# Two-layer encoder with gated feed-forwards, windowed attention and gated depthwise convolution

A Trainium2 kernel in raw Bass, and a series of changes to it. Each change is traced through the code, then its result is given.

Each of two layers runs a gated feed-forward, a mixing stage of windowed attention with sinks beside a gated depthwise convolution, and a second feed-forward. The sync engine streams weights into a four-slot ring; ScalarE makes a float32r high part and GpSimd the low part, and TensorE multiplies high and low parts in three matmuls into rotating PSUM banks. VectorE scales the banks by `rstd`, applies the convolution taps and updates `x`. Each normalisation passes from a TensorE column sum through ScalarE's square root into `std` and VectorE's reciprocal into `rstd`. Dependencies, including those within one engine, are ordered by counting semaphores, some of which start at a ring or bank depth.

## The inputs

The reference program's inputs, by name, type and shape:

~~~text
x: float32 [1, 512, 1024]
ffn1_norm: float32 [2, 1024]
ffn1_w_gate: float32 [2, 1024, 2816]
ffn1_w_up: float32 [2, 1024, 2816]
ffn1_w_down: float32 [2, 2816, 1024]
mix_norm: float32 [2, 1024]
w_in: float32 [2, 1024, 1792]
conv_w: float32 [2, 31, 512]
conv_b: float32 [2, 512]
conv_ln_g: float32 [2, 512]
conv_ln_b: float32 [2, 512]
attn_sink: float32 [2, 8]
out_norm_conv: float32 [2, 512]
out_norm_attn: float32 [2, 512]
w_out: float32 [2, 1024, 1024]
ffn2_norm: float32 [2, 1024]
ffn2_w_gate: float32 [2, 1024, 2816]
ffn2_w_up: float32 [2, 1024, 2816]
ffn2_w_down: float32 [2, 2816, 1024]
final_norm: float32 [1024]
~~~

## The kernel

This version passes the check below. Parts that the changes do not touch are left out, as marked.

~~~python
import math
from contextlib import ExitStack
import numpy as np
import concourse.bass as bass
from concourse import mybir
P = 128
D_MODEL, SEQ, DEPTH, D_FF = 1024, 512, 2, 2816
D_CONV, CONV_WIDTH, HEAD_DIM = 512, 31, 64
N_Q_HEADS, N_KV_HEADS = 8, 2
GROUP = N_Q_HEADS // N_KV_HEADS
CONV_PAD = CONV_WIDTH // 2
EPS = 1e-6
MASKED = 1e30
ND = D_MODEL // P
NF = D_FF // P
NC = D_CONV // P
NB = SEQ // P
RING = 4
BANKS = 4
DOWN = (6, 6, 5, 5)
assert sum(DOWN) == NF
IN_TILES = ["a0", "g0", "a1", "g1", "k", "v", "q0", "q1", "q2", "q3", "a2", "g2", "a3", "g3"]
IN_SLOTS = [(t,) for t in range(12)] + [(12, 0), (12, 1), (13, 0), (13, 1)]
FFN_SLOTS, MIX_SLOTS = 2 * NF + 4 * ND, 24
LAYER_SLOTS = 2 * FFN_SLOTS + MIX_SLOTS
FFN_TURNS, MIX_TURNS = 2 * NF + ND, 32
LAYER_TURNS = 2 * FFN_TURNS + MIX_TURNS
OUT_A_TURN, OUT_C_TURN = 16, 24
assert LAYER_SLOTS % RING == 0 and LAYER_TURNS % BANKS == 0
STATS = ["ffn1", "mix", "attn", "mean", "var", "conv", "ffn2"]
ROOTS = [s for s in STATS if s != "mean"]
G_MIX, G_FFN2, G_NEXT = 0, 8, 16
CONV_W = 24
CONV_B = CONV_W + NC * CONV_WIDTH
LN_G, LN_B, G_CONV, G_ATTN = CONV_B + 4, CONV_B + 8, CONV_B + 12, CONV_B + 16
SINK = CONV_B + 20
N_PAR = SINK + N_Q_HEADS
ALU = mybir.AluOpType
ACT = mybir.ActivationFunctionType
# ... lines 40 to 42 left out
def keys_of(b):
    first = max(0, b - 1)
    return first, min(NB, b + 2) - first
def slope(kv, c):
    return 2.0 ** (-8.0 * (kv * GROUP + c + 1) / N_Q_HEADS)
def attention_turns():
    turns = [("scores", 0, c) for c in range(GROUP)]
    for g in range(2 * NB):
        for c in range(GROUP):
            if g + 1 < 2 * NB:
                turns.append(("scores", g + 1, c))
            turns.append(("turned", g, c))
    return {use: n for n, use in enumerate(turns)}
ATT = attention_turns()
ATT_BANKS = 3
N_GROUPS = 2 * NB
N_UNITS = N_GROUPS * GROUP
TAP_OPS = CONV_WIDTH + 1
def encoder(nc, xT, first_gain, params, w_gu, w_down, w_in, w_out, out):
    with ExitStack() as ctx:
        def sb(name, shape, dt=F32, stack=ctx):
            return stack.enter_context(nc.sbuf_tensor(name, shape, dt))
        def sem(name):
            return ctx.enter_context(nc.semaphore(name))
        x = sb("x", [P, ND, SEQ])
        xs_hi = sb("xs_hi", [P, ND, SEQ], F32R)
        xs_lo = sb("xs_lo", [P, ND, SEQ], F32R)
        stage = sb("stage", [P, RING, 8 * P])
        w_hi = sb("w_hi", [P, RING, 8 * P], F32R)
# ... lines 72 to 83 left out
        gain0 = sb("gain0", [P, ND])
        par = sb("par", [P, N_PAR])
        neg_sink = sb("neg_sink", [P, N_Q_HEADS])
        neg_max = sb("neg_max", [P, 2, GROUP])
# ... lines 88 to 95 left out
        with ExitStack() as region:
# ... lines 97 to 99 left out
            glu = sb("glu", [P, NC, SEQ + 2 * CONV_PAD], F32, region)
            y_conv = sb("y_conv", [P, NC, SEQ], F32, region)
            odd_taps = sb("odd_taps", [P, SEQ], F32, region)
            q_hi = sb("q_hi", [P, NC, SEQ], F32R, region)
# ... lines 104 to 108 left out
            y_attn = sb("y_attn", [P, NC, SEQ], F32, region)
        y_hi, y_lo = q_hi, q_lo
        with ExitStack() as region:
            result = sb("result", [P, ND, SEQ], F32, region)
            dist_int = sb("dist_int", [P, 3 * P], I32, region)
            dist_neg = sb("dist_neg", [P, 3 * P], F32, region)
        bank = [ctx.enter_context(nc.psum_tensor(f"bank{i}", [P, SEQ], F32)) for i in range(8)]
        att_bank, side_bank = bank[4:7], bank[7]
        landed = [sem(f"landed{i}") for i in range(RING)]
        in_landed = sem("in_landed")
        par_landed = sem("par_landed")
        hi_made = sem("hi_made")
        split = sem("split")
# ... lines 122 to 130 left out
        x_hi_made = sem("x_hi_made")
        x_split = sem("x_split")
        squared = sem("squared")
        sq_added = sem("sq_added")
        stat_made = sem("stat_made")
        std_made = sem("std_made")
        rstd_made = sem("rstd_made")
        consts_v = sem("consts_v")
        consts_p = sem("consts_p")
# ... lines 140 to 170 left out
        def slot_no(l, n):
            return l * LAYER_SLOTS + n
        def turn_no(l, n):
            return l * LAYER_TURNS + n
        def stat_no(l, name):
            return l * len(STATS) + STATS.index(name)
        def root_no(l, name):
            return l * len(ROOTS) + ROOTS.index(name)
        def prep_no(l, which):
            return l * 3 + which
        def chunk(t, m):
            return t[:, m, :] if isinstance(m, int) else t[:, bass.ds(m, 1), :].rearrange("p o n -> p (o n)")
        def column(t, m):
            return t[:, m:m + 1] if isinstance(m, int) else t[:, bass.ds(m, 1)]
        FFNS = [(0, 0, 0, 0, "ffn1"), (FFN_SLOTS + MIX_SLOTS, FFN_TURNS + MIX_TURNS, NF, 2, "ffn2")]
        MIX_S, MIX_T = FFN_SLOTS, FFN_TURNS
        TAPS_PER_TILE, TAPS_PER_GROUP = 5, 8
        block = ctx.enter_context(nc.Block())
        @block.sync
        def _(sp):
            sp.dma_start(gain0[:], first_gain).then_inc(in_landed, 16)
            sp.dma_start(x[:], xT.rearrange("(k p) n -> p k n", p=P)).then_inc(in_landed, 16)
            def load(l, n, r, src, width):
                sp.wait_ge(split, slot_no(l, n) + 1)
                sp.dma_start(stage[:, r, 0:width], src).then_inc(landed[r], 16)
            def ffn_loads(l, which, base):
                with sp.Fori(0, 2 * NF // RING) as i:
                    for j in range(RING):
                        src = w_gu[bass.ds(l, 1), which, bass.ds(i * RING + j, 1)]
                        load(l, base + i * RING + j, j, src.rearrange("o t p n -> p (o t n)"), 8 * P)
                if which == 0:
                    sp.wait_ge(x_split, prep_no(l, 0) * ND + ND)
                    sp.dma_start(par[:], params[bass.ds(l, 1)].rearrange("o p n -> p (o n)")).then_inc(par_landed, 16)
                with sp.Fori(0, ND) as m:
                    at = 0
                    for j, count in enumerate(DOWN):
                        src = w_down[bass.ds(l, 1), which, bass.ds(m, 1), :, at:at + count * P]
                        load(l, base + 2 * NF + m * 4 + j, j, src.rearrange("o t p n -> p (o t n)"), count * P)
                        at += count * P
            with sp.Fori(0, DEPTH) as l:
                ffn_loads(l, 0, 0)
                for s, (t, *half) in enumerate(IN_SLOTS):
                    width = 4 * P if half else 8 * P
                    start = 4 * P * half[0] if half else 0
                    src = w_in[bass.ds(l, 1), t, :, start:start + width].rearrange("o p n -> p (o n)")
                    load(l, MIX_S + s, s % RING, src, width)
                for s in range(8):
                    src = w_out[bass.ds(l, 1), s].rearrange("o p n -> p (o n)")
                    load(l, MIX_S + 16 + s, s % RING, src, 8 * P)
                ffn_loads(l, 1, FFN_SLOTS + MIX_SLOTS)
            out_v = out.rearrange("(k p) n -> p k n", p=P)
            for m in range(ND):
                sp.wait_ge(result_made, m + 1)
                sp.dma_start(out_v[:, m, :], result[:, m, :]).then_inc(stored, 16)
            sp.wait_ge(stored, 16 * ND)
        @block.gpsimd
        def _(pool):
            pool.sem_inc(split, RING)
            nc.gpsimd.iota(dist_int[:], pattern=[[-1, 3 * P]], base=P, channel_multiplier=1).then_inc(consts_p, 1)
            nc.gpsimd.memset(ident[:], 0.0).then_inc(consts_p, 1)
            pool.wait_ge(consts_p, 2)
            nc.gpsimd.affine_select(out=ident[:], in_=ident[:], compare_op=ALU.not_equal, fill=1.0, base=0,
                                    pattern=[[-1, P]], channel_multiplier=1).then_inc(consts_p, 1)
            pool.wait_ge(consts_v, 3)
            nc.gpsimd.affine_select(out=dist[:], in_=dist[:], compare_op=ALU.is_ge, fill=MASKED, base=0,
                                    pattern=[[1, 3 * P]], channel_multiplier=-1).then_inc(consts_p, 1)
            pool.wait_ge(consts_p, 4)
            nc.gpsimd.affine_select(out=dist[:], in_=dist[:], compare_op=ALU.is_ge, fill=MASKED, base=2 * P,
                                    pattern=[[-1, 3 * P]], channel_multiplier=1).then_inc(consts_p, 1)
            def low(l, n, r):
                pool.wait_ge(hi_made, slot_no(l, n) + 1)
                nc.gpsimd.tensor_tensor(w_lo[:, r, :], stage[:, r, :], w_hi[:, r, :].bitcast(F32),
                                        ALU.subtract).then_inc(split, 1)
            def add_square(prep, m, first=False):
                pool.wait_ge(squared, prep * ND + m + 1)
                if not first:
                    pool.wait_ge(sq_added, prep * ND + m)
                nc.gpsimd.tensor_tensor(sq_sum[:], zeros[:] if first else sq_sum[:], sq[:],
                                        ALU.add).then_inc(sq_added, 1)
            def ffn_steps(l, base, next_prep, last):
                with pool.Fori(0, NF // 2) as i:
                    for j in range(4):
                        low(l, base + i * 4 + j + RING, j)
                at = base + 2 * NF
                for j in range(4):
                    low(l, at + RING + j, j)
                add_square(next_prep, 0, first=True)
                with pool.Fori(1, ND - 1) as m:
                    for j in range(4):
                        low(l, at + m * 4 + RING + j, j)
                    add_square(next_prep, m)
                if not last:
                    for j in range(4):
                        low(l, at + ND * 4 + j, j)
                add_square(next_prep, ND - 1)
            pool.wait_ge(small_made, 1)
            for m in range(ND):
                add_square(0, m, first=m == 0)
            with pool.Fori(0, DEPTH) as l:
                for j in range(RING):
                    low(l, j, j)
                ffn_steps(l, 0, prep_no(l, 1), last=False)
                for s in range(16):
                    low(l, MIX_S + s + RING, s % RING)
                for s in range(4):
                    low(l, MIX_S + 16 + s + RING, s % RING)
                    for m in (2 * s, 2 * s + 1):
                        pool.wait_ge(evicted, turn_no(l, MIX_T + OUT_A_TURN + m) + 1 + BANKS)
                        nc.gpsimd.tensor_tensor(x[:, m, :], x[:, m, :], work[:, m % BANKS, :],
                                                ALU.add).then_inc(x_half, 1)
                for s in range(4):
                    low(l, MIX_S + 20 + s + RING, s % RING)
                    for m in (2 * s, 2 * s + 1):
                        add_square(prep_no(l, 2), m, first=m == 0)
                ffn_steps(l, FFN_SLOTS + MIX_SLOTS, prep_no(l, 3), last=True)
        @block.scalar
        def _(act):
            def high(l, n, r, uses):
                act.wait_ge(landed[r], uses * 16 + 16)
                act.wait_ge(used, slot_no(l, n) + 1)
                nc.scalar.activation(w_hi[:, r, :], stage[:, r, :], ACT.Copy).then_inc(hi_made, 1)
            def uses_of(l, n, r):
                return l * (LAYER_SLOTS // RING) + n
            def prepare(prep, m, gain, gain_at, first=False):
                nc.scalar.activation(xs_hi[:, m, :], x[:, m, :], ACT.Copy,
                                     scale=gain[:, gain_at + m:gain_at + m + 1]).then_inc(x_hi_made, 1)
                if not (first and m == 0):
                    act.wait_ge(sq_added, prep * ND + m)
                nc.scalar.activation(sq[:], x[:, m, :], ACT.Square).then_inc(squared, 1)
            def root(l, name, source, count):
                act.wait_ge(stat_made, stat_no(l, name) + 1)
                act.wait_ge(rstd_made, root_no(l, name))
                nc.scalar.activation(std[:], source[:], ACT.Sqrt, bias=eps[:], scale=1.0 / count).then_inc(std_made, 1)
            def ffn_steps(l, base, turns, name, last):
                root(l, name, side_bank, D_MODEL)
                with act.Fori(0, NF // 2) as i:
                    for j in range(2):
                        f = i * 2 + j
                        high(l, base + f * 2 + RING, 2 * j, uses_of(l, base // RING + 1 + i, 0))
                        act.wait_ge(evicted, turn_no(l, turns + f * 2) + 1 + BANKS)
                        nc.scalar.activation(work[:, 2 * j, :], work[:, 2 * j, :], ACT.Silu).then_inc(silu_made, 1)
                        high(l, base + f * 2 + 1 + RING, 2 * j + 1, uses_of(l, base // RING + 1 + i, 0))
                at = base + 2 * NF
                def down(m):
                    for j in range(4):
                        high(l, at + m * 4 + RING + j, j, uses_of(l, at // RING + 1 + m, 0))
                with act.Fori(0, ND - 1) as m:
                    down(m)
                if not last:
                    down(ND - 1)
            act.wait_ge(small_made, 1)
            act.wait_ge(in_landed, 32)
            for m in range(ND):
                prepare(0, m, gain0, 0, first=True)
            with act.Fori(0, DEPTH) as l:
# ... lines 326 to 328 left out
                def mix_high(s):
                    high(l, MIX_S + s + RING, s % RING, uses_of(l, (MIX_S + s) // RING + 1, 0))
                def tile_ready(t):
                    act.wait_ge(evicted, turn_no(l, MIX_T + t) + 1 + BANKS)
                def sigmoid(c, t):
                    tile_ready(t)
                    nc.scalar.activation(work[:, t % BANKS, :], work[:, t % BANKS, :],
                                         ACT.Sigmoid).then_inc(sig_made, 1)
                def exp_scores(g, c):
                    b, kv = divmod(g, 2)
                    n = keys_of(b)[1] * P
                    unit = prob[:, g % 2, c, 0:n]
                    act.wait_ge(att_freed, l * len(ATT) + ATT["scores", g, c] + 1)
                    nc.scalar.activation(unit, unit, ACT.Exp, bias=neg_max[:, g % 2, c:c + 1], scale=-1.0,
                                         accum_out=p_sum[:, g % 2, c:c + 1]).then_inc(exped, 1)
                def exp_sink(g):
                    act.wait_ge(sink_ready, l * N_GROUPS + g + 1)
                    nc.scalar.activation(sink_exp[:, g % 2, :], sink_arg[:, g % 2, :], ACT.Exp).then_inc(sink_exped, 1)
                def normalise(g):
                    act.wait_ge(r_den_made, l * N_GROUPS + g + 1)
                    act.wait_ge(exped, l * N_UNITS + g * GROUP + GROUP)
                    for c in range(GROUP):
                        unit = prob[:, g % 2, c, 0:keys_of(g // 2)[1] * P]
                        nc.scalar.activation(unit, unit, ACT.Copy, scale=r_den[:, g % 2, c:c + 1]).then_inc(normed, 1)
                def turned_high(g, c):
                    n = keys_of(g // 2)[1]
                    act.wait_ge(turned, l * N_UNITS + g * GROUP + c + 1)
                    if g >= 2 and c == 0:
                        act.wait_ge(o_made, l * N_GROUPS + g - 1)
                    src = att_bank[ATT["turned", g, c] % ATT_BANKS][:, 0:n * P].rearrange("p (k q) -> p k q", q=P)
                    nc.scalar.activation(pt_hi[:, g % 2, 0:n, c, :], src, ACT.Copy).then_inc(pt_hi_made, 1)
                root(l, "mix", side_bank, D_MODEL)
                for t in range(10):
# ... lines 362 to 365 left out
                    elif name == "k":
                        tile_ready(t)
                        nc.scalar.activation(k_hi[:], work[:, t % BANKS, :], ACT.Copy).then_inc(qk_hi, 1)
                    elif name[0] == "q":
                        c = int(name[1])
                        tile_ready(t)
                        nc.scalar.activation(q_hi[:, c, :], work[:, t % BANKS, :], ACT.Copy).then_inc(qk_hi, 1)
                        if c == 0:
                            act.wait_ge(v_turned, l + 1)
                            nc.scalar.activation(v_hi[:].rearrange("p b d -> p (b d)"), side_bank[:],
                                                 ACT.Copy).then_inc(v_hi_made, 1)
                for c in range(GROUP):
                    exp_scores(0, c)
# ... lines 379 to 399 left out
                for c in range(NC):
                    if c == 0:
                        act.wait_ge(o_evicted, l * N_GROUPS + N_GROUPS)
                        act.wait_ge(glu_made, l * NC + NC)
                    nc.scalar.activation(xs_hi[:, c, :], y_attn[:, c, :], ACT.Copy,
                                         scale=par[:, G_ATTN + c:G_ATTN + c + 1]).then_inc(y_hi_made, 1)
                    nc.scalar.activation(work[:, c, :], y_attn[:, c, :], ACT.Square).then_inc(y_squared, 1)
                root(l, "attn", side_bank, D_CONV)
                for s in range(16, 20):
                    mix_high(s)
                for c in range(NC):
                    if c == 0:
                        act.wait_ge(x_half, l * ND + ND)
                    act.wait_ge(centred, l * NC + c + 1)
                    nc.scalar.activation(work[:, c, :], y_conv[:, c, :], ACT.Square).then_inc(y_squared, 1)
                root(l, "var", att_bank[2], D_CONV)
                for c in range(NC):
                    act.wait_ge(ln_scaled, l * NC + c + 1)
                    nc.scalar.activation(y_conv[:, c, :], y_conv[:, c, :], ACT.Silu,
                                         bias=par[:, LN_B + c:LN_B + c + 1],
                                         scale=par[:, LN_G + c:LN_G + c + 1]).then_inc(ln_silu, 1)
                    act.wait_ge(ln_silu, l * NC + c + 1)
                    nc.scalar.activation(y_hi[:, c, :], y_conv[:, c, :], ACT.Copy,
                                         scale=par[:, G_CONV + c:G_CONV + c + 1]).then_inc(y_hi_made, 1)
                for c in range(NC):
                    nc.scalar.activation(work[:, c, :], y_conv[:, c, :], ACT.Square).then_inc(y_squared, 1)
                root(l, "conv", side_bank, D_CONV)
                for s in range(20, 24):
                    mix_high(s)
                    for m in (2 * (s - 20), 2 * (s - 20) + 1):
                        act.wait_ge(x_made, l * ND + m + 1)
                        prepare(prep_no(l, 2), m, par, G_FFN2)
                ffn_steps(l, FFN_SLOTS + MIX_SLOTS, FFN_TURNS + MIX_TURNS, "ffn2", last=True)
            root(DEPTH, "ffn1", side_bank, D_MODEL)
        @block.vector
        def _(dve):
            dve.sem_inc(evicted, BANKS)
            nc.vector.memset(ones[:], 1.0).then_inc(consts_v, 1)
            dve.wait_ge(consts_p, 1)
            nc.vector.tensor_copy(dist[:], dist_int[:]).then_inc(consts_v, 1)
            dve.wait_ge(consts_v, 2)
            nc.vector.tensor_scalar(dist_neg[:], dist[:], -1.0, None, ALU.mult)
            nc.vector.memset(eps[:], EPS)
            nc.vector.memset(zeros[:], 0.0)
            for c in range(NC):
                for kv in range(N_KV_HEADS):
                    nc.vector.memset(q_scale[HEAD_DIM * kv:HEAD_DIM * (kv + 1), c:c + 1],
                                     -1.0 / (math.sqrt(HEAD_DIM) * slope(kv, c)))
            dve.drain().then_inc(small_made, 1)
            dve.wait_ge(small_made, 1)
            nc.vector.tensor_tensor(dist[:], dist[:], dist_neg[:], ALU.max).then_inc(consts_v, 1)
            def split_x(prep, m, gain, gain_at):
                dve.wait_ge(x_hi_made, prep * ND + m + 1)
                nc.vector.scalar_tensor_tensor(chunk(xs_lo, m), chunk(x, m), column(gain, gain_at + m),
                                               chunk(xs_hi, m).bitcast(F32), ALU.mult,
                                               ALU.subtract).then_inc(x_split, 1)
            def recip(l, name):
                dve.wait_ge(std_made, root_no(l, name) + 1)
                nc.vector.reciprocal(rstd[:], std[:]).then_inc(rstd_made, 1)
            def rstd_ready(l, name):
                dve.wait_ge(rstd_made, root_no(l, name) + 1)
            def tile_summed(l, slot):
                dve.wait_ge(used, slot_no(l, slot) + 1 + RING)
            def scale_tile(b, w, inc=1):
                nc.vector.tensor_tensor(work[:, w, :], bank[b][:], rstd[:], ALU.mult).then_inc(evicted, inc)
            def own(l, turn):
                dve.wait_ge(evicted, turn_no(l, turn) + 1 + BANKS)
            def ffn_steps(l, base, turns, h_base, prep, name, gain_at):
                recip(l, name)
                with dve.Fori(0, NF // 2) as i:
                    rstd_ready(l, name)
                    for j in range(2):
                        f = i * 2 + j
                        h_no = l * 2 * NF + h_base + f
                        for part in (2 * j, 2 * j + 1):
                            tile_summed(l, base + i * 4 + part)
                            scale_tile(part, part)
                        own(l, turns + f * 2 + 1)
                        dve.wait_ge(silu_made, h_no + 1)
                        nc.vector.tensor_tensor(work[:, 2 * j + 1, :], work[:, 2 * j, :], work[:, 2 * j + 1, :],
                                                ALU.mult).then_inc(h_made, 1)
                        dve.wait_ge(h_made, h_no + 1)
                        nc.vector.tensor_scalar(chunk(h_hi, f), work[:, 2 * j + 1, :], 1.0, None,
                                                ALU.mult).then_inc(h_hi_made, 1)
                        dve.wait_ge(h_hi_made, h_no + 1)
                        nc.vector.tensor_tensor(chunk(h_lo, f), work[:, 2 * j + 1, :], chunk(h_hi, f).bitcast(F32),
                                                ALU.subtract).then_inc(h_split, 1)
                with dve.Fori(0, ND // 4) as i:
                    dve.wait_ge(par_landed, l * 16 + 16)
                    for j in range(4):
                        m = i * 4 + j
                        tile_summed(l, base + 2 * NF + m * 4 + 3)
                        nc.vector.scalar_tensor_tensor(chunk(x, m), bank[j][:], 0.5, chunk(x, m), ALU.mult,
                                                       ALU.add).then_inc(evicted, 1)
                        own(l, turns + 2 * NF + m)
                        nc.vector.tensor_scalar(chunk(xs_hi, m), chunk(x, m), column(par, gain_at + m), None,
                                                ALU.mult).then_inc(x_hi_made, 1)
                        split_x(prep, m, par, gain_at)
                        dve.wait_ge(sq_added, prep * ND + m)
                        nc.vector.tensor_tensor(sq[:], chunk(x, m), chunk(x, m), ALU.mult).then_inc(squared, 1)
            dve.wait_ge(in_landed, 32)
            for m in range(ND):
                split_x(0, m, gain0, 0)
            with dve.Fori(0, DEPTH) as l:
                ffn_steps(l, 0, 0, 0, prep_no(l, 1), "ffn1", G_MIX)
                def turn(t):
                    return MIX_T + t
                def in_summed(t):
                    tile_summed(l, MIX_S + (t if t < 12 else 13 + 2 * (t - 12)))
                def tile(t, inc=1):
                    in_summed(t)
                    scale_tile(t % BANKS, t % BANKS, inc)
                def out_summed(slot, m):
                    if m % 2:
                        tile_summed(l, MIX_S + slot + m // 2)
                    else:
                        dve.wait_ge(half_used, l * ND + (slot - 16) + m // 2 + 1)
                def gate(c):
                    ta, tg = IN_TILES.index(f"a{c}"), IN_TILES.index(f"g{c}")
                    own(l, turn(ta))
                    dve.wait_ge(sig_made, l * NC + c + 1)
                    nc.vector.tensor_tensor(glu[:, c, CONV_PAD:CONV_PAD + SEQ], work[:, ta % BANKS, :],
                                            work[:, tg % BANKS, :], ALU.mult).then_inc(glu_made, 1)
                def taps(first, count):
                    for n in range(first, first + count):
                        c, t = divmod(n, TAP_OPS)
                        if t == 0:
                            dve.wait_ge(glu_made, l * NC + c + 1)
                        if t < CONV_WIDTH:
                            h = glu[:, c, t:t + SEQ]
                            w = par[:, CONV_W + c * CONV_WIDTH + t:CONV_W + c * CONV_WIDTH + t + 1]
                        into = y_conv[:, c, :] if t % 2 == 0 else odd_taps[:]
                        if t >= 2 or (c and t == 1):
                            dve.wait_ge(tapped, l * NC * TAP_OPS + n - (t < CONV_WIDTH))
                        if t == CONV_WIDTH:
                            nc.vector.tensor_tensor(y_conv[:, c, :], y_conv[:, c, :], odd_taps[:],
                                                    ALU.add).then_inc(tapped, 1)
                        elif t == 0:
                            nc.vector.tensor_scalar(into, h, w, par[:, CONV_B + c:CONV_B + c + 1], ALU.mult,
                                                    ALU.add).then_inc(tapped, 1)
                        elif t == 1:
                            nc.vector.tensor_scalar(into, h, w, None, ALU.mult).then_inc(tapped, 1)
                        else:
                            nc.vector.scalar_tensor_tensor(into, h, w, into, ALU.mult, ALU.add).then_inc(tapped, 1)
                def low_qk(t, n, hi, lo):
                    own(l, turn(t))
                    dve.wait_ge(qk_hi, l * (NC + 1) + n + 1)
                    nc.vector.tensor_tensor(lo, work[:, t % BANKS, :], hi.bitcast(F32),
                                            ALU.subtract).then_inc(qk_split, 1)
                def bias_scores(g, c, first_tap):
                    b, kv = divmod(g, 2)
# ... lines 551 to 563 left out
                def sink_args(g):
                    kv = g % 2
                    dve.wait_ge(att_freed, l * len(ATT) + ATT["scores", g, GROUP - 1] + 1)
                    nc.vector.tensor_tensor(sink_arg[:, g % 2, :], neg_max[:, g % 2, :],
                                            par[:, SINK + kv * GROUP:SINK + (kv + 1) * GROUP],
                                            ALU.add).then_inc(sink_ready, 1)
                def denominators(g):
                    dve.wait_ge(sink_exped, l * N_GROUPS + g + 1)
                    dve.wait_ge(exped, l * N_UNITS + g * GROUP + GROUP)
                    nc.vector.tensor_tensor(den[:, g % 2, :], p_sum[:, g % 2, :], sink_exp[:, g % 2, :],
                                            ALU.add).then_inc(den_made, 1)
                    dve.wait_ge(den_made, l * N_GROUPS + g + 1)
                    nc.vector.reciprocal(r_den[:, g % 2, :], den[:, g % 2, :]).then_inc(r_den_made, 1)
                def turned_low(g, c):
                    n = keys_of(g // 2)[1]
                    dve.wait_ge(pt_hi_made, l * N_UNITS + g * GROUP + c + 1)
                    src = att_bank[ATT["turned", g, c] % ATT_BANKS][:, 0:n * P].rearrange("p (k q) -> p k q", q=P)
                    nc.vector.tensor_tensor(pt_lo[:, g % 2, 0:n, c, :], src, pt_hi[:, g % 2, 0:n, c, :].bitcast(F32),
                                            ALU.subtract).then_inc(att_freed, 1)
                def evict_o(g):
                    b, kv = divmod(g, 2)
                    rows = slice(HEAD_DIM * kv, HEAD_DIM * (kv + 1))
                    dve.wait_ge(o_made, l * N_GROUPS + g + 1)
                    nc.vector.tensor_copy(y_attn[rows, :, b * P:(b + 1) * P],
                                          side_bank[rows, :].rearrange("p (c q) -> p c q", q=P)).then_inc(o_evicted, 1)
                nc.vector.memset(glu[:, :, 0:CONV_PAD], 0.0).then_inc(padded, 1)
                nc.vector.memset(glu[:, :, CONV_PAD + SEQ:], 0.0).then_inc(padded, 1)
                nc.vector.tensor_scalar(neg_sink[:], par[:, SINK:SINK + N_Q_HEADS], -1.0, None,
                                        ALU.mult).then_inc(neg_sink_made, 1)
                dve.wait_ge(padded, l * 2 + 2)
                dve.wait_ge(neg_sink_made, l + 1)
# ... lines 595 to 605 left out
                for t in range(4, 10):
                    name = IN_TILES[t]
                    if name[0] == "q":
                        c = int(name[1])
                        in_summed(t)
                        nc.vector.scalar_tensor_tensor(work[:, t % BANKS, :], bank[t % BANKS][:], q_scale[:, c:c + 1],
                                                       rstd[:], ALU.mult, ALU.mult).then_inc(evicted, 1)
                    else:
                        tile(t)
# ... lines 615 to 650 left out
                for c in range(NC):
                    dve.wait_ge(y_hi_made, l * 2 * NC + c + 1)
                    nc.vector.scalar_tensor_tensor(xs_lo[:, c, :], y_attn[:, c, :], par[:, G_ATTN + c:G_ATTN + c + 1],
                                                   xs_hi[:, c, :].bitcast(F32), ALU.mult,
                                                   ALU.subtract).then_inc(y_split, 1)
                taps(done, NC * TAP_OPS - done)
# ... lines 657 to 660 left out
                        dve.wait_ge(x_half, l * ND + m - BANKS + 1)
                    out_summed(16, m)
                    scale_tile(m % BANKS, m % BANKS)
                for c in range(NC):
                    if c == 0:
                        dve.wait_ge(stat_made, stat_no(l, "mean") + 1)
                        dve.wait_ge(tapped, (l * NC + NC) * TAP_OPS)
                    nc.vector.scalar_tensor_tensor(y_conv[:, c, :], side_bank[:], -1.0 / D_CONV, y_conv[:, c, :],
                                                   ALU.mult, ALU.add).then_inc(centred, 1)
                dve.wait_ge(centred, l * NC + NC)
                recip(l, "var")
                rstd_ready(l, "var")
                for c in range(NC):
                    dve.wait_ge(y_squared, l * 3 * NC + NC + c + 1)
                    nc.vector.tensor_tensor(y_conv[:, c, :], y_conv[:, c, :], rstd[:],
                                            ALU.mult).then_inc(ln_scaled, 1)
                for c in range(NC):
                    dve.wait_ge(y_hi_made, l * 2 * NC + NC + c + 1)
                    nc.vector.scalar_tensor_tensor(y_lo[:, c, :], y_conv[:, c, :],
                                                   par[:, G_CONV + c:G_CONV + c + 1],
                                                   y_hi[:, c, :].bitcast(F32), ALU.mult,
                                                   ALU.subtract).then_inc(y_split, 1)
                recip(l, "conv")
                rstd_ready(l, "conv")
                for m in range(ND):
                    out_summed(20, m)
                    scale_tile(m % BANKS, m % BANKS)
                    own(l, turn(OUT_C_TURN + m))
                    nc.vector.tensor_tensor(x[:, m, :], x[:, m, :], work[:, m % BANKS, :],
                                            ALU.add).then_inc(x_made, 1)
                    dve.wait_ge(x_made, l * ND + m + 1)
                    split_x(prep_no(l, 2), m, par, G_FFN2)
                ffn_steps(l, FFN_SLOTS + MIX_SLOTS, FFN_TURNS + MIX_TURNS, NF, prep_no(l, 3), "ffn2", G_NEXT)
            recip(DEPTH, "ffn1")
            rstd_ready(DEPTH, "ffn1")
            for m in range(ND):
                nc.vector.scalar_tensor_tensor(result[:, m, :], x[:, m, :], par[:, G_NEXT + m:G_NEXT + m + 1],
                                               rstd[:], ALU.mult, ALU.mult).then_inc(result_made, 1)
        @block.tensor
        def _(pe):
            pe.sem_inc(used, RING)
            def triple(to, wh, wl, mh, ml, first, last):
                nc.tensor.matmul(to, wh, mh, start=first, stop=False)
                nc.tensor.matmul(to, wh, ml, start=False, stop=False)
                return nc.tensor.matmul(to, wl, mh, start=False, stop=last)
            def weights(r, i):
                at = slice(i * P, (i + 1) * P)
                return w_hi[:, r, at], w_lo[:, r, at]
            def take(l, n):
                pe.wait_ge(split, slot_no(l, n) + 1 + RING)
            def open_bank(l, turn):
                pe.wait_ge(evicted, turn_no(l, turn) + 1)
            def statistic(l, name):
                pe.wait_ge(sq_added, l * 3 * ND + {"ffn1": ND, "mix": 2 * ND, "ffn2": 3 * ND}[name])
                nc.tensor.matmul(side_bank[:], ones[:], sq_sum[:], start=True, stop=True).then_inc(stat_made, 1)
            def statistic_of(l, to, ready, base, chunks):
                for c in range(NC):
                    pe.wait_ge(ready, base + (c + 1))
                    last = nc.tensor.matmul(to, ones[:], chunks[:, c, :], start=c == 0, stop=c == NC - 1)
                last.then_inc(stat_made, 1)
            def model_tile(l, n, r, turn, b, prep=None, part=(0, ND)):
# ... lines 722 to 725 left out
                for k in range(first, end):
                    if prep is not None:
                        pe.wait_ge(x_split, prep * ND + k + 1)
                    last = triple(bank[b][:], *weights(r, k - first), xs_hi[:, k, :], xs_lo[:, k, :], k == 0,
                                  k == ND - 1)
                last.then_inc(used, 1)
            def ffn_steps(l, base, turns, h_base, prep, name):
                for j in range(4):
                    model_tile(l, base + j, j, turns + j, j, prep if j == 0 else None)
                    if j == 0:
                        statistic(l, name)
                with pe.Fori(1, NF // 2) as i:
                    for j in range(4):
                        model_tile(l, base + i * 4 + j, j, turns + i * 4 + j, j)
                with pe.Fori(0, ND // 4) as i:
                    for j in range(4):
                        turn = turns + 2 * NF + i * 4 + j
                        open_bank(l, turn)
                        f = 0
                        for s, count in enumerate(DOWN):
                            take(l, base + 2 * NF + (i * 4 + j) * 4 + s)
                            pe.wait_ge(h_split, l * 2 * NF + h_base + f + count)
                            for k in range(count):
                                last = triple(bank[j][:], *weights(s, k), h_hi[:, f, :], h_lo[:, f, :], f == 0,
                                              f == NF - 1)
                                f += 1
                            last.then_inc(used, 1)
            pe.wait_ge(consts_v, 1)
            pe.wait_ge(consts_p, 3)
            with pe.Fori(0, DEPTH) as l:
                ffn_steps(l, 0, 0, 0, prep_no(l, 0), "ffn1")
                def in_tile(t):
                    if t < 12:
                        model_tile(l, MIX_S + t, t % RING, MIX_T + t, t % BANKS, prep_no(l, 1) if t == 0 else None)
                    else:
                        for half in range(2):
                            s = 12 + 2 * (t - 12) + half
                            model_tile(l, MIX_S + s, s % RING, MIX_T + t, t % BANKS,
                                       part=(4 * half, 4 * half + 4))
# ... lines 765 to 815 left out
                pe.wait_ge(evicted, turn_no(l, MIX_T + IN_TILES.index("v")) + 1 + BANKS)
                pe.wait_ge(std_made, root_no(l, "mix") + 1)
                for b in range(NB):
                    last = nc.tensor.transpose(side_bank[:, b * P:(b + 1) * P],
# ... lines 820 to 836 left out
                def attn_stat():
                    pe.wait_ge(o_evicted, l * N_GROUPS + N_GROUPS)
                    statistic_of(l, side_bank[:], y_squared, l * 3 * NC, work)
                out_tiles(16, OUT_A_TURN, xs_hi, xs_lo, 0, attn_stat)
                pe.wait_ge(std_made, root_no(l, "attn") + 1)
                for c in range(NC):
                    pe.wait_ge(tapped, (l * NC + c + 1) * TAP_OPS)
                    last = nc.tensor.matmul(side_bank[:], ones[:], y_conv[:, c, :], start=c == 0, stop=c == NC - 1)
                last.then_inc(stat_made, 1)
                statistic_of(l, att_bank[2][:], y_squared, l * 3 * NC + NC, work)
                def conv_stat():
                    statistic_of(l, side_bank[:], y_squared, l * 3 * NC + 2 * NC, work)
                out_tiles(20, OUT_C_TURN, y_hi, y_lo, NC, conv_stat)
                ffn_steps(l, FFN_SLOTS + MIX_SLOTS, FFN_TURNS + MIX_TURNS, NF, prep_no(l, 2), "ffn2")
            pe.wait_ge(sq_added, (DEPTH * 3 + 1) * ND)
            nc.tensor.matmul(side_bank[:], ones[:], sq_sum[:], start=True, stop=True).then_inc(stat_made, 1)
def by_partition(v):
    return v.reshape(v.shape[0], -1, P).transpose(0, 2, 1)
def tiles_of(w, n_out):
    *lead, k, n = w.shape
    w = w.reshape(*lead, k // P, P, n // n_out, n_out)
    d = len(lead)
    w = w.transpose(*range(d), d + 2, d + 1, d, d + 3)
    return w.reshape(*lead, n // n_out, P, k // P * n_out)
def heads_paired(v, axis):
    shape = v.shape
    v = v.reshape(*shape[:axis], N_KV_HEADS, GROUP, HEAD_DIM, *shape[axis + 1:])
    return v.swapaxes(axis, axis + 1).reshape(shape)
def kernel(**inputs):
# ... lines 866 to 869 left out
    conv_w = a["conv_w"].transpose(0, 2, 1).reshape(DEPTH, NC, P, CONV_WIDTH).transpose(0, 2, 1, 3)
    params = np.concatenate([
        by_partition(a["mix_norm"]), by_partition(a["ffn2_norm"]), by_partition(next_norm),
        conv_w.reshape(DEPTH, P, NC * CONV_WIDTH), by_partition(a["conv_b"]), by_partition(a["conv_ln_g"]),
# ... lines 874 to 877 left out
    def gate_up(ffn):
        both = np.stack([tiles_of(a[f"{ffn}_w_gate"], P), tiles_of(a[f"{ffn}_w_up"], P)], axis=2)
        return both.reshape(DEPTH, 2 * NF, P, 8 * P)
# ... lines 881 to 901 left out
    args = [nc.dram_tensor(k, v.shape, mybir.dt.from_np(v.dtype), kind="ExternalInput").ap()
            for k, v in arrays.items()]
    out = nc.dram_tensor("out", (D_MODEL, SEQ), F32, kind="ExternalOutput").ap()
# ... lines 905 to 908 left out
~~~

## The check

Each version is built for the chip and then run in the instruction-level simulator with its race detector on. The run must end, and the outputs must be finite and agree with the reference within bounds. A version can fail by a data race (a PSUM bank conflict among them), a semaphore race, a deadlock, NaN or inf, wrong values, a read of memory that it has not written, or a refusal by the build. The simulator fills memory that was never written with NaN and refuses most reads of bytes that still belong to an earlier tile.

## Change 1, to the kernel above

~~~diff
--- before.py
+++ after.py
@@ -209,6 +209,8 @@
                         at += count * P
             with sp.Fori(0, DEPTH) as l:
                 ffn_loads(l, 0, 0)
+                sp.wait_ge(x_split, prep_no(l, 0) * ND + ND)
+                sp.dma_start(par[:], params[bass.ds(l, 1)].rearrange("o p n -> p (o n)")).then_inc(par_landed, 16)
                 for s, (t, *half) in enumerate(IN_SLOTS):
                     width = 4 * P if half else 8 * P
                     start = 4 * P * half[0] if half else 0
~~~

The sync block now issues a second load of the layer's `params` into `par`, with its own increment of `par_landed`, after the first feed-forward's loads. Two things are to be checked: whether a `par_landed` count of `l * 16 + 16` still means that layer `l`'s parameters are in `par`, and whether the second write of `par` is ordered against every engine's reads of it.

`dve.wait_ge(par_landed, l * 16 + 16)` asks for 16 in layer 0 and 32 in layer 1. Each load adds 16 and a layer now issues two, so layer 0 alone brings the count to 32. Layer 1's wait can pass before its own parameters have landed; the count no longer names a layer.

The new load waits for `x_split` at 8 in layer 0, which the eight opening `split_x` operations already gave. Beyond that it follows only the last down load, slot 44 + 31 = 75, which waits for `split` at 76: the initial 4 plus slots 0 to 71. GpSimd makes slots 68 to 71 in its trip `m` = 5, after `add_square` for chunk 4. VectorE is thus known to be past chunk 4's square and no further.

Chunk 5's `split_x` still reads `column(gain, gain_at + m)`, with `par` as its gain, unordered against the DMA's write of `par`. This race falls in layer 0, before the miscount can matter. There both loads bring equal bytes, so the miscount is what could harm a chip.

Verdict: it fails with a data race.

Result: the version failed with a data race.

~~~text
RaceCondition: Single-core race (core 0)
WRITE(par) without proper synchronization with prior op READ(par) which is DVE instruction #156, but this WRITE is only synchronized with DVE instructions through #153. The current op is SDMA packets on HWDGE queue of SP (qSPDynamicHW) engines 0,1,2,3,4,5,6,7,8,9,10,11,12,13,14,15 (#79 on engine 0).
[cut]
~~~

## Change 2, to the kernel above

~~~diff
--- before.py
+++ after.py
@@ -299,7 +299,7 @@
                 nc.scalar.activation(sq[:], x[:, m, :], ACT.Square).then_inc(squared, 1)
             def root(l, name, source, count):
                 act.wait_ge(stat_made, stat_no(l, name) + 1)
-                act.wait_ge(rstd_made, root_no(l, name))
+                act.wait_ge(rstd_made, root_no(l, name) + 1)
                 nc.scalar.activation(std[:], source[:], ACT.Sqrt, bias=eps[:], scale=1.0 / count).then_inc(std_made, 1)
             def ffn_steps(l, base, turns, name, last):
                 root(l, name, side_bank, D_MODEL)
@@ -434,6 +434,7 @@
         @block.vector
         def _(dve):
             dve.sem_inc(evicted, BANKS)
+            dve.sem_inc(rstd_made, 1)
             nc.vector.memset(ones[:], 1.0).then_inc(consts_v, 1)
             dve.wait_ge(consts_p, 1)
             nc.vector.tensor_copy(dist[:], dist_int[:]).then_inc(consts_v, 1)
@@ -457,7 +458,7 @@
                 dve.wait_ge(std_made, root_no(l, name) + 1)
                 nc.vector.reciprocal(rstd[:], std[:]).then_inc(rstd_made, 1)
             def rstd_ready(l, name):
-                dve.wait_ge(rstd_made, root_no(l, name) + 1)
+                dve.wait_ge(rstd_made, root_no(l, name) + 2)
             def tile_summed(l, slot):
                 dve.wait_ge(used, slot_no(l, slot) + 1 + RING)
             def scale_tile(b, w, inc=1):
~~~

The vector block raises `rstd_made` by one at its start, and the waits in `root` and `rstd_ready` each ask for one more. Two things are to be checked: whether each wait on `rstd_made` is met by the same reciprocal as before the offset, and whether the first `root` can pass its raised wait on the initial increment alone.

`rstd_made` now equals one plus the number of completed reciprocals, since `dve.sem_inc(rstd_made, 1)` stands before every `recip` and each reciprocal adds one. `rstd_ready` asks for `root_no(l, name) + 2`, which takes `root_no + 1` reciprocals: for layer 0's `"ffn1"` it asks for 2, the initial one plus the reciprocal just issued. `scale_tile` therefore reads `rstd` after its write. `root` asks for `root_no + 1`, which takes `root_no` reciprocals: for `"mix"` it is 2, so the first reciprocal has read `std` before ScalarE overwrites it. At the end, `root(DEPTH, "ffn1", ...)` asks for 13, which is one plus twelve, and `rstd_ready` for 14.

The first `root` asks for 1. The vector block supplies that without waiting for ScalarE, so the one other wait in `root` is for `stat_made` at 1. No reciprocal has read `std` by then, so nothing needs protecting. The square root raises `std_made` to 1, `recip` passes its own wait, and the chain starts without a circle between the two engines.

Verdict: it passes the check.

Result: the version passed the check.

## Change 3, to the kernel above

~~~diff
--- before.py
+++ after.py
@@ -419,7 +419,7 @@
                                          bias=par[:, LN_B + c:LN_B + c + 1],
                                          scale=par[:, LN_G + c:LN_G + c + 1]).then_inc(ln_silu, 1)
                     act.wait_ge(ln_silu, l * NC + c + 1)
-                    nc.scalar.activation(y_hi[:, c, :], y_conv[:, c, :], ACT.Copy,
+                    nc.scalar.activation(xs_hi[:, NC + c, :], y_conv[:, c, :], ACT.Copy,
                                          scale=par[:, G_CONV + c:G_CONV + c + 1]).then_inc(y_hi_made, 1)
                 for c in range(NC):
                     nc.scalar.activation(work[:, c, :], y_conv[:, c, :], ACT.Square).then_inc(y_squared, 1)
@@ -529,7 +529,7 @@
                             h = glu[:, c, t:t + SEQ]
                             w = par[:, CONV_W + c * CONV_WIDTH + t:CONV_W + c * CONV_WIDTH + t + 1]
                         into = y_conv[:, c, :] if t % 2 == 0 else odd_taps[:]
-                        if t >= 2 or (c and t == 1):
+                        if t >= 2:
                             dve.wait_ge(tapped, l * NC * TAP_OPS + n - (t < CONV_WIDTH))
                         if t == CONV_WIDTH:
                             nc.vector.tensor_tensor(y_conv[:, c, :], y_conv[:, c, :], odd_taps[:],
~~~

ScalarE's scaled copy of `y_conv` now goes to `xs_hi[:, NC + c, :]` instead of `y_hi`, and `taps` no longer waits on `tapped` at `t == 1` of later channels. Two things are to be checked: whether the `y_hi` reads by VectorE and `out_tiles` find that copy, and whether the `odd_taps` write at `t == 1` is ordered after the previous channel's final add.

`y_hi, y_lo = q_hi, q_lo` makes `y_hi` the query buffer. With the copy sent to `xs_hi[:, NC + c, :]`, `y_hi` is no longer filled with the convolution output, and both VectorE's subtraction and `out_tiles` read the old contents. The subtraction takes off the same `y_hi` that is multiplied later, so the two parts still add up to the scaled `y_conv` but for rounding, while the product with the weights' low part uses the wrong values. All this comes after the taps.

`TAP_OPS` is 32. Channel 0's final add is `n` = 31; it reads `odd_taps` after waiting for `tapped` at 31, which covers `n` = 0 to 30. Channel 1's `t == 0` operation waits only on `glu_made`. Its `t == 1` operation, `n` = 33, writes `odd_taps` and now has no wait, so nothing orders it after the add's read: a race.

The Trainium skill's VectorE page measures that one intervening Vector operation removes a stale read. Here a write follows a read, with `t == 0` between: the check's rule is broken, and no page says that a value on the chip would change.

Verdict: it fails with a data race.

Result: the version failed with a data race.

~~~text
RaceCondition: Single-core race (core 0)
WRITE(odd_taps) without proper synchronization with prior op READ(odd_taps) which is DVE instruction #216, but this WRITE is only synchronized with DVE instructions through #215.
Prior Instruction I-2649 : DVE TensorTensor wait:S[tapped]>=R[DVE_tmp_2646] out=[dt.float32@y_conv_set:[[2048, 128], [1, 512]]] in=[dt.float32@y_conv_set:[[2048, 128], [1, 512]], dt.float32@odd_taps_set:[[512, 128], [1, 512]]] op=AluOpType.add  update:S[tapped]++1
[cut]
~~~
